# A change to a kernel

A Trainium2 kernel in raw Bass. Each change is traced through the code before it is run; then its result is given, and at the end why.

## The inputs

From the reference program:

~~~python
D_MODEL = 1024
BATCH = 1
SEQ = 512
DEPTH = 1
HEAD_DIM = 64
D_MIX = D_MODEL
GDN_HEADS = (D_MIX // 2) // HEAD_DIM
GDN_WIDTH = GDN_HEADS * HEAD_DIM
SWA_Q_HEADS = (D_MIX - GDN_WIDTH) // HEAD_DIM
SWA_KV_HEADS = 2
SWA_GROUP = SWA_Q_HEADS // SWA_KV_HEADS
SWA_WIDTH = SWA_Q_HEADS * HEAD_DIM
SWA_KV_WIDTH = SWA_KV_HEADS * HEAD_DIM
WINDOW = 128
CONV_WIDTH = 4
CHUNK = 64
D_FF = ((8 * D_MODEL // 3 + 255) // 256) * 256
PROJ_WIDTH = 4 * GDN_WIDTH + 2 * GDN_HEADS + SWA_WIDTH + 2 * SWA_KV_WIDTH
EPS = 1e-6
N_META = 16
N_BRANCH = 4
POOL_WINDOWS = (2, 4, 8, 16)
POOL_GROUP = 64
POOL_W = POOL_GROUP * 4
MLA_HEADS = 8
QK_NOPE = 64
QK_ROPE = 32
V_DIM = 64
Q_RANK = 256
KV_RANK = 128
ROPE_THETA = 10000.0
MLA_W = MLA_HEADS * V_DIM
Q_BLOCK = 128
CONF_W = 256
CONF_K = 31
SC_W = 256
SC_K = 3
IN_W = sum(IN_SPLITS)
_drawn_inputs = setup_inputs
def setup_inputs(seed=0):
    out = dict(first_inputs(seed))
    for name, value in second_inputs(seed + 1).items():
        if name != "x":
            out[name + "_2"] = value
    return out
def setup_inputs(seed=0):
    import zlib
    import numpy as np
    out = dict(_drawn_inputs(seed))
    spreads = {}
    factors = {'q_norm_w': 3.929,
     'k_norm_w': 4.373,
     'gate_bias_2': 8.0,
     'pool_scale_2': 19.297,
     'q_norm_g_2': 8.0,
     'kv_norm_g_2': 8.0,
     'conf_dw_b_2': 6.435,
     'conf_ln_g_2': 23.499,
     'conf_ln_b_2': 50.204,
     'sinks': 4.001}
    for name, (base, spread) in spreads.items():
        noise = np.random.default_rng([zlib.crc32(name.encode()), seed]).standard_normal(out[name].shape)
        drawn = base * np.exp(spread * noise) if base else spread * noise
        out[name] = __import__('jax').numpy.asarray(drawn.astype(out[name].dtype))
    for name, factor in factors.items():
        out[name] = (out[name] * factor).astype(out[name].dtype)
    return out
~~~

## The kernel

This version passes the check below. Parts that the changes do not touch are left out, as marked.

~~~python
from contextlib import ExitStack
import numpy as np
import concourse.bass as bass
from concourse import mybir
F32 = mybir.dt.float32
F32R = mybir.dt.float32r
ALU = mybir.AluOpType
ACT = mybir.ActivationFunctionType
AX = mybir.AxisListType
P = 128
D = 1024
KD = D // P
T = 512
META = 16
TM = T + META
HD = 64
GH = 8
NJ = GH // 2
CH = 64
NC = T // CH
WIN = 128
NB = T // WIN
# ... lines 23 to 45 left out
def shape_constants():
# ... lines 47 to 66 left out
    sel = np.zeros((40, NJ, P))
# ... lines 68 to 97 left out
def program(nc, a, out, known):
    ctx = ExitStack()
    counted, reached = {}, {}
    with ctx:
        sems = {}
        def sem(name):
            if name not in sems:
                sems[name] = ctx.enter_context(nc.semaphore(name))
            return sems[name]
        def signal(stage, *index):
            reached[stage] = reached.get(stage, 0) + 1
            counted[(stage,) + index] = reached[stage]
            return sem(stage), 1
        def done(stage, *index):
            return sem(stage), (known[(stage,) + index] if known else 1)
        def sb(name, width, rows=P):
            return ctx.enter_context(nc.sbuf_tensor(name, [rows, width], F32))
        banks = [ctx.enter_context(nc.psum_tensor(f"bank{i}", [P, 512], F32)) for i in range(8)]
        xT = sb("xT", KD * T)[:, :].rearrange("p (k t) -> p k t", k=KD)
        NS = 3
# ... lines 118 to 128 left out
        with ExitStack() as over:
            wscratch = over.enter_context(nc.sbuf_tensor("wscratch", [P, 4 * PANEL], F32))
        whi = [ctx.enter_context(nc.sbuf_tensor(f"whi{i}", [P, PANEL], F32R)) for i in range(2)]
        wlo = [ctx.enter_context(nc.sbuf_tensor(f"wlo{i}", [P, PANEL], F32R)) for i in range(2)]
        with ExitStack() as over:
            hscratch = over.enter_context(nc.sbuf_tensor("hscratch", [P, 2 * KD * TM], F32))
        hsplit = ctx.enter_context(nc.sbuf_tensor("hsplit", [P, 2 * KD * TM], F32R))
        h_split = hsplit[:, :].rearrange("p (s k t) -> p s k t", s=2, k=KD)
        h_even = hsplit[:, 0:2 * KD * T].rearrange("p (s k t) -> p s k t", s=2, k=KD)
        ARENA = 19960
        with ExitStack() as over:
            arena = over.enter_context(nc.sbuf_tensor("arena", [P, ARENA], F32))
        KA = FFN_PARTS[0][1]
        with ExitStack() as over:
            a_buf = over.enter_context(nc.sbuf_tensor("a_split", [P, 2 * KA * T], F32R))
        act_split = a_buf[:, :].rearrange("p (s k t) -> p s k t", s=2, k=KA)
        ctx.enter_context(nc.sbuf_tensor("ybr_place", [P, 10 * T], F32))
        m_buf = ctx.enter_context(nc.sbuf_tensor("m_split", [P, 2 * KD * T], F32R))
        mix_split = m_buf[:, :].rearrange("p (s k t) -> p s k t", s=2, k=KD)
# ... lines 148 to 150 left out
        def cst(name, rows=P):
            o, w = CONST_W[name]
            return consts[0:rows, o:o + w]
        ident, ones, onesbd = cst("ident"), cst("ones"), cst("onesbd")
# ... lines 155 to 167 left out
        hmeta = small_cut.take(8 * META)
        cA_all = small_cut.take(NC * NJ).rearrange("p (n j) -> p n j", n=NC)
# ... lines 170 to 172 left out
        rq = small_cut.take(NB * GH)
# ... lines 174 to 177 left out
        epsc, eps64, eps96 = small_cut.take(1), small_cut.take(1), small_cut.take(1)
        cols = small_cut.take(128)
        warm = small_cut.take(1)
        A1 = Cut(arena)
        qkv = A1.take(12 * T).rearrange("p (m t) -> p m t", m=12)
        gz = A1.take(NJ * T).rearrange("p (m t) -> p m t", m=NJ)
        sq = A1.take(4 * T).rearrange("p (m t) -> p m t", m=4)
        gates = A1.take(2 * T)
        glog, grow = gates[:, 0:T], gates[:, T:2 * T]
        hsq = [tb[i][:, 0:T] for i in range(2)]
        sacc = acc_buf[:, 0:T]
        row_buf = [A1.take(T) for _ in range(2)]
        base1 = A1.at
# ... lines 191 to 196 left out
        kpad = B2.take(4 * T).rearrange("p (g h t) -> p g h t", g=2, h=2)
# ... lines 198 to 208 left out
        diag = C1b.take(4 * P).rearrange("p (b t) -> p b t", b=4)
        adaacc = [post[:, 0:512], post[:, 512:1024]]
        G1, G2 = Cut(arena, base1), Cut(hscratch)
        by_chunk = lambda t: t.rearrange("p (n c) -> p n c", n=NC)
# ... lines 213 to 215 left out
        gE, gW, gA = ([by_chunk(t[:, j, :]) for j in range(NJ)] for t in (t1_all, t2_all, ta_all))
        spare = [G1.take(T) for _ in range(2)]
        kdq = [G2.take(2 * T).rearrange("p (t c) -> p t c", t=2) for _ in range(NJ)]
        dd = [G2.take(2 * T).rearrange("p (t c) -> p t c", t=2) for _ in range(NJ)]
        a32_flat = [spare[0], spare[1], post[:, 0:T], post[:, T:2 * T]]
# ... lines 221 to 226 stand in the diff
        M2 = Cut(arena, base2)
        q_mla = M2.take(8 * T).rearrange("p (h t) -> p h t", h=8)
        k_mla = M2.take(8 * TM).rearrange("p (h t) -> p h t", h=8)
# ... lines 230 to 234 left out
        mpR = [arena[:, ARENA - (i + 1) * WIN:ARENA - i * WIN] for i in range(2)]
# ... lines 236 to 266 left out
        def w_cols(w, c0, n, k0=0, kn=None):
            kn = kn or w.shape[0] // P - k0
            return w[k0 * P:(k0 + kn) * P, c0:c0 + n].rearrange("(k p) n -> p k n", p=P)
        def panel(name, kn, width, parts, split=True):
# ... lines 271 to 280 left out
        def cols_panel(name, w, c0, n=256):
# ... lines 282 to 299 left out
        for part, (c0, n) in enumerate(FFN_PARTS):
# ... lines 301 to 309 left out
        for name, c0 in seg.items():
# ... lines 311 to 329 left out
        for half in range(2):
# ... lines 331 to 339 left out
        for i, (name, kn, width, parts) in enumerate(panels):
# ... lines 341 to 343 left out
        def W(name):
            i = index_of[name]
            _, kn, width, _ = panels[i]
            return ring[i % NS][:, 0:kn * width].rearrange("p (k n) -> p k n", k=kn)
        def split_of(name):
            _, kn, width, _ = panels[index_of[name]]
# ... lines 350 to 366 left out
        def let_go(*key):
            held.discard(place[key][0])
        def fill(*key):
            return sem(f"bank{place[key][0]}_filled"), 1
        def filled(*key):
            return sem(f"bank{place[key][0]}_filled"), place[key][1]
        def read(*key):
            return sem(f"bank{place[key][0]}_read"), 1
        def copied(*key):
            return sem(f"bank{place[key][0]}_read"), place[key][1]
        def bank(*key):
            return banks[place[key][0]]
        def arrived(name, n=1):
            return sem("ld_" + name), 16 * n
# ... lines 381 to 400 left out
        def splitter(eng, whole, rest):
            at = [0]
            def step(half=None):
# ... lines 404 to 408 left out
                _, kn, width, _ = panels[index_of[name]]
                n = kn * width
                c = slice(n // 2 if half == 1 else 0, n // 2 if half == 0 else n)
                whole_panel, hi, lo = (t[:, c] for t in (ring[index_of[name] % NS], whi[i % 2], wlo[i % 2]))
                if whole:
# ... lines 414 to 416 left out
                    ins = whole(hi, whole_panel)
                    if half != 0:
                        ins.then_inc(*signal("w_hi", name))
                else:
                    eng.wait_ge(*done("w_hi", name))
                    ins = rest(lo, whole_panel, hi.bitcast(F32))
                    if half != 0:
                        ins.then_inc(*signal("w_lo", name))
            return step
# ... lines 426 to 432 stand in the diff
                kn = hi.shape[1]
                for k in range(kn):
# ... lines 435 to 441 stand in the diff
                o = open_tile(pe, "sum" + tag)
                pe.wait_ge(*done("sqsum" + tag, KD - 2))
                for b in range(4):
                    mm(o[:, b:b + 1], sacc[:, b * P:(b + 1) * P], ones[:, 0:1], start=True, stop=False)
                    if b == 0:
                        pe.wait_ge(*done("xsq" + tag, KD - 1))
                    last = mm(o[:, b:b + 1], hsq[1][:, b * P:(b + 1) * P], ones[:, 0:1], start=False, stop=True)
                last.then_inc(*fill("sum" + tag))
            def norm_spread(tag, dg):
                o = open_tile(pe, "spread" + tag)
                pe.wait_ge(*done("diag" + tag))
# ... lines 453 to 455 left out
            def ada_rows(i):
                o = open_tile(pe, "adar", i)
                pe.wait_ge(*done("cs"))
                for h in range(2):
                    pe.wait_ge(*loaded(f"ada{i}{h}"))
# ... lines 461 to 464 left out
            def ada_turn(i):
                o = open_tile(pe, "ada", i)
# ... lines 467 to 469 left out
                last.then_inc(*fill("ada", i))
            def ada(i):
                o = open_tile(pe, "ada", i)
                pe.wait_ge(*done("adaacc", i))
                for c in range(4):
                    last = mm(o[:, c:c + 1], adaacc[i % 2][:, c * P:(c + 1) * P], ones[:, 0:1], start=True, stop=True)
                last.then_inc(*fill("ada", i))
            pe.wait_ge(*arrived("const"))
            pe.wait_ge(*arrived("x", 2))
# ... lines 479 to 488 left out
            pe.wait_ge(*arrived("rows", 20))
# ... lines 490 to 494 left out
            o = open_tile(pe, "spreadmeta")
            pe.wait_ge(*done("diagmeta"))
            mm(o[:, 0:META], ones[0:META, :], rbc[0:META, 0:META], start=True, stop=True).then_inc(*fill("spreadmeta"))
# ... lines 498 to 500 left out
            hx = lambda s, k: h_even[:, s, k, :]
            def first_tiles(name, chunk_ready, parts, order=range(KD)):
                outs = [open_tile(pe, *part[0]) for part in parts]
                pe.wait_ge(*done("w_lo", name))
                hi, lo = split_of(name)
                for at, k in enumerate(order):
                    pe.wait_ge(*chunk_ready(k))
                    for o, (key, c0, n, rhs) in zip(outs, parts):
# ... lines 509 to 511 left out
                        if at == len(order) - 1:
                            last.then_inc(*fill(*key))
# ... lines 514 to 518 left out
            def head_lengths(m):
                if m == 0:
                    length_tile[0] = open_tile(pe, "hsum", hold=True)
                    pe.wait_ge(*arrived("const_rest"))
# ... lines 523 to 527 left out
            for m in range(12):
                if m == 0:
                    first_tiles("qkv0", h_ready("1"), [(("pj", c), P * c, T, hx) for c in range(2)])
                elif m > 1:
                    project(("pj", m), f"qkv{m // 2}", P * (m % 2), P, hx, T, release=m % 2 == 1)
                if m >= 4:
                    head_lengths(m - 4)
                if m >= 5 and m % 2 == 1:
                    ada((m - 5) // 2 + 4)
            project(("ab",), "abk", 0, P, hx, T)
            project(("sk",), "abk", 40, P, hx, T, release=True)
            project(("sv",), "sv", 0, P, hx, T, release=True)
            o = open_tile(pe, "sksum")
# ... lines 541 to 550 stand in the diff
                    if turned == 0:
                        pe.wait_ge(*done("grows"))
                    for n in range(NC):
                        for h in range(2):
                            last = mm(o[h * HD:(h + 1) * HD, n * 64:n * 64 + 40], src[0:r1, n * CH:(n + 1) * CH],
                                      ident[0:r1, r0:r1], start=True, stop=True)
                    last.then_inc(*fill("cols", turned))
            query_tile = open_tile(pe, "sqsum", hold=True)
            def query_lengths(m):
                pe.wait_ge(*done("hsq", 9 + m))
                for b in range(NB):
# ... lines 562 to 580 stand in the diff
                last = tr(o[:, b * P:(b + 1) * P], sv[:, b * P:(b + 1) * P], ident)
            last.then_inc(*fill("vs"))
            def sw_scores(u):
                b, hp = SWU[u]
                k0, wk = (0, WIN) if b == 0 else ((b - 1) * WIN, 2 * WIN)
                if u == 0:
                    pe.wait_ge(*done("kpad"))
                o = open_tile(pe, "ss", u)
                for p in range(2):
                    last = mm(o[:, p * wk:(p + 1) * wk], sq[:, hp, b * WIN:(b + 1) * WIN],
                              kpad[:, hp // 2, p, k0:k0 + wk], start=True, stop=True)
                last.then_inc(*fill("ss", u))
# ... lines 593 to 638 left out
            def turned(name, j, left):
# ... lines 640 to 777 left out
            hx = lambda s, k: h_split[:, s, k, real]
# ... lines 779 to 796 left out
                o = open_tile(pe, "py", m)
# ... lines 798 to 903 left out
            def mix_quarter(x):
# ... lines 905 to 921 left out
                hi, lo = split_of(name)
# ... lines 923 to 955 left out
            for half in range(2):
                fo = [open_tile(pe, "fo", b, half, hold=True) for b in range(4)]
                for kp in range(2):
                    pe.wait_ge(*done("w_lo", f"wo{half}{kp}"))
                    hi, lo = split_of(f"wo{half}{kp}")
# ... lines 961 to 1076 left out
                    nc.gpsimd.tensor_tensor(sacc, sacc, hsq[m % 2], ALU.add).then_inc(*signal("sqsum" + tag, m))
# ... lines 1078 to 1108 left out
        def _(act):
# ... lines 1110 to 1129 left out
            for k in range(KD):
                act.wait_ge(*filled("x", k))
                A(xT[:, k, :], bank("x", k)[:, :], ACT.Copy).then_inc(*read("x", k))
            act.wait_ge(*filled("meta"))
            A(hmeta, bank("meta")[:, 0:8 * META], ACT.Copy).then_inc(*read("meta"))
            def root(tag, out, key, scale, bias):
                act.wait_ge(*filled(*key))
                A(out, bank(*key)[0:out.shape[0], 0:out.shape[1]], ACT.Sqrt, bias=bias, scale=scale).then_inc(*read(*key))
            act.wait_ge(*filled("vec"))
            A(V1[:, :], bank("vec")[:, 0:V1_N], ACT.Copy).then_inc(*signal("v1"))
            A(V2[:, :], bank("vec")[:, P:P + V2_N], ACT.Copy).then_inc(*read("vec"))
            split_hi = splitter(act, lambda hi, src: A(hi, src, ACT.Copy), None)
            def hi_part(stage, index, dst, src):
                A(dst, src, ACT.Copy).then_inc(*signal(stage + "_hi", *index))
            def modulate(tag, scale, shift):
                for k in range(KD + 1):
                    if k < KD:
                        act.wait_ge(*done("xn" + tag, k))
                        A(hpre[:, k, :], hpre[:, k, :], ACT.Identity, scale=scale[:, k:k + 1],
                          bias=modT[:, shift + k:shift + k + 1]).then_inc(*signal("mod" + tag, k))
# ... lines 1150 to 1154 left out
            A(row_buf[1][0:1, :], bank("adar", 3)[0:1, :], ACT.Copy).then_inc(*read("adar", 3))
# ... lines 1156 to 1158 left out
            def conv_in(m):
# ... lines 1160 to 1162 left out
                A(raw[m % 3][:, 3:], bank("pj", m)[:, :], ACT.Copy).then_inc(*read("pj", m))
            def conv_out(m):
                act.wait_ge(*done("conv", m, 3))
                A(qkv[:, m, :], qkv[:, m, :], ACT.Silu).then_inc(*signal("silu", m))
            act.wait_ge(*done("rawpad"))
            def head_square(m):
# ... lines 1169 to 1171 left out
                A(hsq[m % 2], qkv[:, m, :], ACT.Square).then_inc(*signal("hsq", m))
            for m in range(14):
                if m < 12:
                    conv_in(m)
                    if m % 2:
                        split_hi()
                if m >= 2:
# ... lines 1179 to 1184 stand in the diff
            A(row_buf[0][0:40, :], bank("hsum")[0:40, :], ACT.Sqrt, bias=epsc[0:40, :]).then_inc(*read("hsum"))
            act.wait_ge(*filled("sk"))
            A(sk, bank("sk")[:, :], ACT.Copy).then_inc(*read("sk"))
# ... lines 1188 to 1191 left out
            A(sv, bank("sv")[:, :], ACT.Copy).then_inc(*read("sv"))
            split_hi()
            act.wait_ge(*filled("sksum"))
            A(row_buf[1], bank("sksum")[:, :], ACT.Sqrt, bias=epsc, scale=1.0 / HD).then_inc(*read("sksum"))
            act.wait_ge(*copied("ab"))
            A(gate_tmp[0][32:40, :], gate_tmp[3][32:40, :], ACT.Exp, scale=-1.0).then_inc(*signal("egb"))
            act.wait_ge(*arrived("gate", 3))
# ... lines 1199 to 1202 left out
            A(gate_tmp[2][0:8, :], gate_tmp[2][0:8, :], ACT.Ln, bias=1.0).then_inc(*signal("lnabs"))
            for m in range(4):
                act.wait_ge(*filled("sq", m))
                A(sq[:, m, :], bank("sq", m)[:, :], ACT.Copy).then_inc(*read("sq", m))
                if m >= 2:
                    act.wait_ge(*done("sqsum_step", m - 2))
                act.wait_ge(*copied("sq", m))
                A(hsq[(9 + m) % 2], sq[:, m, :], ACT.Square).then_inc(*signal("hsq", 9 + m))
                if m % 2:
                    split_hi()
            colv = cols.rearrange("p (n s j) -> p n s j", n=NC, s=4)
            def decays(j):
                rows0 = by_chunk(bank("rows", j, 0)[:, :])
                if j == 0:
                    act.wait_ge(*copied("cols", 1))
                    A(cA_all, colv[:, :, 0, :], ACT.Exp).then_inc(*signal("cAexp"))
                act.wait_ge(*filled("rows", j, 0))
                act.wait_ge(*done("cBarg", j))
                A(gA[j], rows0, ACT.Exp).then_inc(*signal("gx", j))
                A(eglast[j], rows0[:, :, CH - 1], ACT.Exp).then_inc(*signal("eglast", j))
# ... lines 1223 to 1228 stand in the diff
                for h in range(2):
# ... lines 1230 to 1242 stand in the diff
                b, hp = SWU[u]
                wk = WIN if b == 0 else 2 * WIN
                act.wait_ge(*done("snmax", u))
                if u >= 2:
                    act.wait_ge(*filled("st", u - 2))
                s2 = 2 * (u % 8)
                for p in range(2):
                    A(pr[u % 2][:, p * wk:(p + 1) * wk], sc[u % 2][:, p * wk:(p + 1) * wk], ACT.Exp,
                      bias=snmax[:, s2 + p:s2 + p + 1], accum_out=ssumx[:, s2 + p:s2 + p + 1])\
                        .then_inc(*signal("sexp", u, p))
                A(sesk[:, s2:s2 + 2], sesk[:, s2:s2 + 2], ACT.Exp).then_inc(*signal("sesk", u))
            def sw_copy(u):
# ... lines 1255 to 1260 left out
                A(prT[u % 2][:, 0:n], bank("st", u)[:, 0:n], ACT.Copy).then_inc(*read("st", u))
            def sw_result(u):
                b, hp = SWU[u]
                if hp == 3:
                    act.wait_ge(*filled("so", b))
                    A(sq[:, :, b * WIN:(b + 1) * WIN], bank("so", b)[:, :].rearrange("p (h t) -> p h t", h=4),
                      ACT.Copy).then_inc(*read("so", b))
# ... lines 1268 to 1274 left out
            def move(name, j, dst):
                act.wait_ge(*filled(name, j))
                A(dst, by_chunk(bank(name, j)[:, :]), ACT.Copy).then_inc(*read(name, j))
            act.wait_ge(*done("skn"))
            act.wait_ge(*done("kpad0"))
# ... lines 1280 to 1286 stand in the diff
                    move("tA", j - 1, gA[j - 1])
                window(j)
            for j in range(NJ):
                move("d2", j, gE[j])
                move("d2T", j, by_chunk(dd[j][:, 1, :]))
                window(NJ + 1 + j)
            for j in range(NJ):
                move("d4", j, by_chunk(dd[j][:, 0, :]))
# ... lines 1295 to 1300 left out
            for j in range(NJ):
                window(4 * NJ + 1 + j)
                act.wait_ge(*copied("gz", j))
                A(gz[:, j, :], gz[:, j, :], ACT.Silu).then_inc(*signal("gzs", j))
# ... lines 1305 to 1308 left out
            for j in range(NJ):
                for half in range(2):
                    act.wait_ge(*filled("sol", j, half))
                    A(pairs_of(dd[j])[:, 4 * half:4 * half + 4], bank("sol", j, half)[:, :].rearrange("p (n t c) -> p n t c", n=4, t=2),
                      ACT.Copy).then_inc(*read("sol", j, half))
# ... lines 1314 to 1318 left out
            def head_root():
                act.wait_ge(*filled("osum"))
                A(hss, bank("osum")[:, 0:NB * GH], ACT.Sqrt, bias=epsc, scale=1.0 / HD).then_inc(*read("osum"))
# ... lines 1322 to 1332 left out
            def square_of(tag, m):
                if m == KD - 2:
                    load_sqrt()
                if m >= 3:
                    act.wait_ge(*done("sqsum" + tag, m - 2))
# ... lines 1338 to 1440 left out
            for m in range(2):
                act.wait_ge(*done("cnorm", m))
                A(conf_sum[:, m, :], conf_sum[:, m, :], ACT.Silu, scale=V1[:, V1_ROWS["ln_g"] + m:V1_ROWS["ln_g"] + m + 1],
                  bias=V1[:, V1_ROWS["ln_b"] + m:V1_ROWS["ln_b"] + m + 1]).then_inc(*signal("csilu", m))
# ... lines 1445 to 1550 left out
            for b in range(4):
                final_square(b, 1)
                act.wait_ge(*done("ftot", b))
                A(frs[:, b:b + 1], fss[:, 2 * b:2 * b + 1], ACT.Sqrt, scale=1.0 / D, bias=epsc).then_inc(*signal("froot", b))
        @block.vector
        def _(dve):
            v = nc.vector
            chain = [0]
            def link(ins):
                chain[0] += 1
                ins.then_inc(sem("dve_chain"), 1)
                dve.wait_ge(sem("dve_chain"), chain[0])
# ... lines 1563 to 1568 left out
            v.memset(eps64, EPS * HD)
            v.memset(eps96, EPS * QD).then_inc(*signal("eps"))
            split_lo = splitter(dve, None, lambda lo, src, hi: tt(lo, src, hi, ALU.subtract))
            def lo_part(stage, index, dst, src, hi):
                dve.wait_ge(*done(stage + "_hi", *index))
                tt(dst, src, hi.bitcast(F32), ALU.subtract).then_inc(*signal(stage, *index))
            def spread(tag, dg):
                dve.wait_ge(*(done("root1") if tag == "1" else copied("sum" + tag)))
# ... lines 1577 to 1583 stand in the diff
                acc = adaacc[i % 2]
                for h in range(2):
                    dve.wait_ge(*loaded(f"ada{i}{h}"))
                    w = W(f"ada{i}{h}")
# ... lines 1588 to 1598 left out
            def ada_mod(i):
                dve.wait_ge(*filled("ada", i))
                tt(modT[:, 4 * i:4 * i + 4], bank("ada", i)[:, 0:4], col("b_ada", 4 * i, 4), ALU.add)\
                    .then_inc(*read("ada", i))
            def normed(tag, stage):
                dve.wait_ge(*filled("spread" + tag))
                for k in range(KD):
                    ins = tt(hpre[:, k, :], xT[:, k, :], bank("spread" + tag)[:, :], ALU.mult)
                    ins.then_inc(*signal(stage, k))
# ... lines 1608 to 1613 left out
            def normed_and_rest(tag, weight=None):
                dve.wait_ge(*filled("spread" + tag))
                for k in range(KD + AHEAD):
                    if k < KD:
                        src = bank("spread" + tag)[:, :]
                        ins = (stt(out=hpre[:, k, :], in0=xT[:, k, :], scalar=col(weight, k), in1=src,
                                   op0=ALU.mult, op1=ALU.mult) if weight else
                               tt(hpre[:, k, :], xT[:, k, :], src, ALU.mult))
                        ins.then_inc(*signal("xn" + tag, k))
# ... lines 1623 to 1630 left out
            dve.wait_ge(*arrived("const"))
# ... lines 1632 to 1646 left out
            dve.wait_ge(*copied("ada", 3))
# ... lines 1648 to 1650 left out
            split_lo()
            dve.wait_ge(*copied("meta"))
            hm = hmeta.rearrange("p (k t) -> p k t", k=KD)
            dve.wait_ge(*filled("spreadmeta"))
            dve.wait_ge(*done("v1"))
# ... lines 1656 to 1662 stand in the diff
            v.memset(raw[2][:, 0:3], 0.0).then_inc(*signal("rawpad"))
            def conv4(m):
                dve.wait_ge(*copied("pj", m))
                tap = lambda k: V2[:, 12 * k + m:12 * k + m + 1]
                ts(qkv[:, m, :], raw[m % 3][:, 0:T], tap(0), None, ALU.mult).then_inc(*signal("conv", m, 0))
                for k in range(1, 4):
                    dve.wait_ge(*done("conv", m, k - 1))
                    stt(out=qkv[:, m, :], in0=raw[m % 3][:, k:k + T], scalar=tap(k), in1=qkv[:, m, :],
                        op0=ALU.mult, op1=ALU.add).then_inc(*signal("conv", m, k))
            for m in range(12):
                conv4(m)
                if m % 2:
                    split_lo()
# ... lines 1676 to 1681 left out
            dve.wait_ge(*arrived("gate", 3))
            link(ts(gate_tmp[1][0:8, :], gate_tmp[3][0:8, :], dtb[0:8, :], None, ALU.add))
            stt(out=gate_tmp[2][0:8, :], in0=gate_tmp[1][0:8, :], scalar=-1.0, in1=gate_tmp[1][0:8, :], op0=ALU.mult, op1=ALU.min)\
# ... lines 1685 to 1690 stand in the diff
            ada_sum(9)
            dve.wait_ge(*copied("sksum"))
            link(v.reciprocal(row_buf[1], row_buf[1]))
# ... lines 1694 to 1704 stand in the diff
            link(tt(gate_tmp[1][0:8, :], gate_tmp[1][0:8, :], gate_tmp[2][0:8, :], ALU.add))
# ... lines 1706 to 1712 stand in the diff
            dve.wait_ge(*copied("ada", 9))
            stt(out=modA2, in0=modT[:, 32:40], scalar=1.0, in1=col("norm2", 0, 8), op0=ALU.add, op1=ALU.mult)\
                .then_inc(*signal("modA2"))
            def sw_bias(u):
                b, hp = SWU[u]
                wk = WIN if b == 0 else 2 * WIN
                dve.wait_ge(*filled("ss", u))
                if u >= 2:
                    dve.wait_ge(*done("sexp", u - 2, 1))
                for p in range(2):
                    h = 2 * hp + p
# ... lines 1724 to 1730 stand in the diff
                link(tt(smax[:, s2:s2 + 2], smax[:, s2:s2 + 2], sinks[:, 2 * hp:2 * hp + 2], ALU.max))
                link(ts(snmax[:, s2:s2 + 2], smax[:, s2:s2 + 2], -1.0, None, ALU.mult))
                tt(sesk[:, s2:s2 + 2], sinks[:, 2 * hp:2 * hp + 2], snmax[:, s2:s2 + 2], ALU.add)\
                    .then_inc(*signal("snmax", u))
            def sw_sum(u):
                s2 = 2 * (u % 8)
                dve.wait_ge(*done("sexp", u, 1))
                dve.wait_ge(*done("sesk", u))
                link(tt(sden[:, s2:s2 + 2], ssumx[:, s2:s2 + 2], sesk[:, s2:s2 + 2], ALU.add))
                v.reciprocal(sden[:, s2:s2 + 2], sden[:, s2:s2 + 2]).then_inc(*signal("srec", u))
            def window(u):
                if u == 0:
                    dve.wait_ge(*arrived("alibi"))
# ... lines 1744 to 1747 left out
            over_c = lambda c: c.unsqueeze(2).broadcast_to([P, NC, CH])
            colv = cols.rearrange("p (n s j) -> p n s j", n=NC, s=4)
            mask64 = lambda name: cst(name).unsqueeze(1).broadcast_to([P, NC, CH])
            whole = lambda *key: by_chunk(bank(*key)[:, :])
            def decay_arg(j):
                dve.wait_ge(*filled("rows", j, 0))
                rows0 = whole("rows", j, 0)
                tt(gE[j], rows0, over_c(colv[:, :, 0, j]), ALU.subtract).then_inc(*signal("ediff", j))
                tt(cB[j], rows0[:, :, CH - 1], colv[:, :, 0, j], ALU.subtract).then_inc(*signal("cBarg", j))
                dve.wait_ge(*done("ediff", j))
                tt(gE[j], gE[j], mask64("future"), ALU.add).then_inc(*signal("emask", j))
            def decay_mul(j):
                dve.wait_ge(*copied("rows", j, 0))
                tt(cB[j], cB[j], colv[:, :, 2, j], ALU.mult).then_inc(*signal("cB", j))
                dve.wait_ge(*done("e", j))
                link(tt(gE[j], gE[j], over_c(colv[:, :, 2, j]), ALU.mult))
                dve.wait_ge(*filled("rows", j, 2))
                tt(gW[j], gE[j], whole("rows", j, 2), ALU.mult).then_inc(*signal("w2", j))
                dve.wait_ge(*done("gx", j))
                tt(gA[j], gA[j], whole("rows", j, 2), ALU.mult).then_inc(*read("rows", j, 2))
                tt(gE[j], gE[j], whole("rows", j, 1), ALU.mult).then_inc(*read("rows", j, 1))
            def sides_out(j):
                dve.wait_ge(*filled("kk", j))
                dve.wait_ge(*copied("rows", j, 1))
                tt(gE[j], whole("kk", j), gE[j], ALU.mult).then_inc(*read("kk", j))
                dve.wait_ge(*filled("kq", j))
# ... lines 1774 to 1780 stand in the diff
                tt(by_chunk(qkv[:, 8 + j, :]), whole("vt", j), over_c(colv[:, :, 3, j]), ALU.mult).then_inc(*read("vt", j))
            def gather(name, j, op=ALU.add):
                dve.wait_ge(*filled(name, j))
                tt(inv[j], inv[j], whole(name, j), op).then_inc(*read(name, j))
            dve.wait_ge(*copied("cols", 1))
            decay_arg(0)
            dve.wait_ge(*copied("sqsum"))
            link(v.reciprocal(rq, rq))
            dve.wait_ge(*done("cAexp"))
            link(tt(cA_all, cA_all, colv[:, :, 1, :], ALU.mult))
# ... lines 1791 to 1794 left out
            for j in range(NJ + 1):
                if j < NJ:
                    sides_out(j)
                if j:
                    dve.wait_ge(*copied("tA", j - 1))
                    tt(by_chunk(dd[j - 1][:, 0, :]), gA[j - 1], mask64("m16"), ALU.mult).then_inc(*signal("D", j - 1))
# ... lines 1801 to 1818 left out
            for j in range(NJ):
                dve.wait_ge(*copied("c32", j))
                gather("c64", j, ALU.subtract)
            split_lo()
            split_lo()
            for j in range(NJ):
                q_j = by_chunk(qkv[:, j, :])
                dve.wait_ge(*done("eg", j))
                dve.wait_ge(*done("qe", j))
                for half in range(2):
# ... lines 1829 to 1835 stand in the diff
                v.tensor_copy(t1_all[:, :, (n + 1) * CH:(n + 2) * CH],
                              bank("su", n)[:, 0:NJ * CH].rearrange("p (j c) -> p j c", j=NJ)).then_inc(*read("su", n))
            for j in range(NJ):
                dve.wait_ge(*filled("go", j))
                dve.wait_ge(*done("osq", j))
                v.tensor_copy(qkv[:, j, :], bank("go", j)[:, :]).then_inc(*read("go", j))
            def head_expand():
                dve.wait_ge(*copied("osum"))
                link(v.reciprocal(hrs, hss))
                for j in range(NJ):
                    v.tensor_copy(a32_flat[j].rearrange("p (c d) -> p c d", d=HD),
                                  hrs[:, 8 * j:8 * j + 8].unsqueeze(2).broadcast_to([P, 8, HD])).then_inc(*signal("oexp", j))
# ... lines 1848 to 1852 left out
            def head_gate(j):
                dve.wait_ge(*copied("ospread", j))
                dve.wait_ge(*done("gzs", j))
                tt(qkv[:, j, :], qkv[:, j, :], gz[:, j, :], ALU.mult).then_inc(*signal("mixg", j))
# ... lines 1857 to 1864 left out
            def residual(key, m, gate):
                dve.wait_ge(*filled(*key))
                stt(out=xT[:, m, :], in0=bank(*key)[:, :], scalar=modT[:, gate + m:gate + m + 1], in1=xT[:, m, :],
                    op0=ALU.mult, op1=ALU.add).then_inc(*read(*key))
# ... lines 1869 to 1906 left out
            lo, hi = slice(0, HD), slice(HD, P)
# ... lines 1908 to 1913 left out
            def taps(n):
                for k in range(tap_at[0], min(tap_at[0] + n, CONF_K)):
                    for m in range(2):
# ... lines 1917 to 1921 left out
                        src = conf_in[m][:, META + k:META + k + T]
                        ins = (ts(conf_sum[:, m, :], src, tap, col("conf_b", m), ALU.mult, ALU.add) if k == 0 else
# ... lines 1924 to 1969 left out
            for m in range(2):
                dve.wait_ge(*copied("xv", m, 1))
                acc = cgx[m][:, 0:T]
                for k in range(SC_K):
                    tap = V2[:, V2_ROWS["sc"] + 2 * k + m:V2_ROWS["sc"] + 2 * k + m + 1]
                    src = short_in[m][:, META + k:META + k + T]
# ... lines 1976 to 2079 left out
            for m in range(2, KD):
                for b in range(4):
# ... lines 2082 to 2089 left out
                    if b:
                        ins = tt(mix_sum[m % 2], mix_sum[m % 2], prod[b % 2], ALU.add)
# ... lines 2092 to 2139 left out
~~~

## The check

Each version is built for the chip and then run in the instruction-level simulator with its race detector on. The run must end, and the outputs must be finite and agree with the reference within bounds. A version can fail by a data race, a semaphore race, a deadlock, NaN or inf, wrong values, a read of memory that it has not written, or a refusal by the build. The simulator fills memory that was never written with NaN and refuses most reads of bytes that still belong to an earlier tile.

## Change 1, to the kernel above

~~~diff
--- before.py
+++ after.py
@@ -221,6 +221,8 @@
         inv_flat = [B2.take(T), sacc, glog, grow]
         a32, inv = [by_chunk(t) for t in a32_flat], [by_chunk(t) for t in inv_flat]
         silug = [tb[i][:, 0:T] for i in range(2)]
+        sel_r = m_buf[:, 3 * T:4 * T]
+        rows_r = [a_buf[:, (22 + i) * T:(23 + i) * T] for i in range(2)]
         E2 = Cut(arena)
         ybr = E2.take(10 * T).rearrange("p (k t) -> p k t", k=10)
         base2 = E2.at
@@ -426,7 +428,7 @@
         @block.tensor
         def _(pe):
             mm, tr = nc.tensor.matmul, nc.tensor.transpose
-            def project(key, name, c0, m, rhs, n, release=False):
+            def project(key, name, c0, m, rhs, n, release=False, between={}):
                 o = open_tile(pe, *key)
                 pe.wait_ge(*done("w_lo", name))
                 hi, lo = split_of(name)
@@ -435,7 +437,10 @@
                     for i, (w, s) in enumerate(((hi, 0), (hi, 1), (lo, 0))):
                         last = mm(o[0:m, 0:n], w[:, k, c0:c0 + m], rhs(s, k), start=k + i == 0,
                                   stop=k == kn - 1 and i == 2)
-                last.then_inc(*fill(*key))
+                    if k == kn - 1:
+                        last.then_inc(*fill(*key))
+                    for work, *index in between.get(k, ()):
+                        work(*index)
                 if release:
                     last_tile_of[name] = key
             def norm_stats(tag):
@@ -541,10 +546,13 @@
             pe.wait_ge(*done("hsq", 8))
             mm(o[:, :], onesbd, hsq[0], start=True, stop=True).then_inc(*fill("sksum"))
             def gate_rows(j):
-                for s, (r0, src) in enumerate(((0, glog), (32, glog), (0, grow))):
+                if j == 0:
+                    pe.wait_ge(*done("sel_r"))
+                    pe.wait_ge(*done("rows_r", 0))
+                for s, (r0, src) in enumerate(((0, rows_r[0]), (0, rows_r[1]), (HD, rows_r[0]))):
                     o = open_tile(pe, "rows", j, s)
-                    selj = cst("sel", 40)[r0:r0 + 8, j * P:(j + 1) * P]
-                    mm(o[:, :], selj, src[r0:r0 + 8, :], start=True, stop=True).then_inc(*fill("rows", j, s))
+                    mm(o[:, :], sel_r[r0:r0 + 40, j * P:(j + 1) * P], src[r0:r0 + 40, :], start=True, stop=True)\
+                        .then_inc(*fill("rows", j, s))
             def gate_cols():
                 for turned, (r0, r1, src) in enumerate(((0, 40, glog), (32, 72, grow))):
                     o = open_tile(pe, "cols", turned)
@@ -562,19 +570,15 @@
                     c = (b * 4 + m) * 2
                     last = mm(query_tile[:, c:c + 2], hsq[(9 + m) % 2][:, b * P:(b + 1) * P], cst("two"), start=True, stop=True)
                 last.then_inc(*(fill("sqsum") if m == 3 else signal("sqsum_step", m)))
+            amid_sq = [{}, {3: [(query_lengths, 0)]}, {3: [(query_lengths, 1)]}, {1: [(query_lengths, 2)], 4: [(ada, 8)]}]
+            amid_gz = [{1: [(ada, 9)], 3: [(query_lengths, 3)], 5: [(gate_cols,)], 7: [(gate_rows, 0)]},
+                       {3: [(gate_rows, 1)]}, {1: [(gate_rows, 2)], 7: [(gate_rows, 3)]}, {}]
             for m in range(4):
-                project(("sq", m), f"sq{m // 2}", P * (m % 2), P, hx, T, release=m % 2 == 1)
-                if m >= 2:
-                    query_lengths(m - 2)
-            query_lengths(2)
-            ada(8)
-            ada(9)
-            gate_cols()
-            query_lengths(3)
-            let_go("sqsum")
+                project(("sq", m), f"sq{m // 2}", P * (m % 2), P, hx, T, release=m % 2 == 1, between=amid_sq[m])
             for m in range(4):
-                gate_rows(m)
-                project(("gz", m), f"gz{m // 2}", P * (m % 2), P, hx, T, release=m % 2 == 1)
+                project(("gz", m), f"gz{m // 2}", P * (m % 2), P, hx, T, release=m % 2 == 1, between=amid_gz[m])
+                if m == 0:
+                    let_go("sqsum")
             o = open_tile(pe, "vs")
             pe.wait_ge(*copied("sv"))
             for b in range(NB):
@@ -1179,6 +1183,9 @@
                     conv_out(m - 2)
                 if 3 <= m < 11:
                     head_square(m - 3)
+            act.wait_ge(*arrived("const_rest"))
+            for r0 in (0, HD):
+                A(sel_r[r0:r0 + 40, :], cst("sel", 40), ACT.Copy).then_inc(*signal("sel_r"))
             act.wait_ge(*filled("ab"))
             A(gate_tmp[3][0:40, :], bank("ab")[0:40, :], ACT.Copy).then_inc(*read("ab"))
             act.wait_ge(*filled("hsum"))
@@ -1223,6 +1230,8 @@
                 A(cB[j], cB[j], ACT.Exp).then_inc(*read("rows", j, 0))
                 act.wait_ge(*done("emask", j))
                 A(gE[j], gE[j], ACT.Exp).then_inc(*signal("e", j))
+            act.wait_ge(*filled("sqsum"))
+            A(rq, bank("sqsum")[:, 0:32], ACT.Sqrt, bias=eps64).then_inc(*read("sqsum"))
             for turned in range(2):
                 act.wait_ge(*filled("cols", turned))
                 cps = bank("cols", turned)[:, :].rearrange("p (n s j h) -> p h s n j", n=NC, s=2, h=2)
@@ -1230,13 +1239,15 @@
                     rows = slice(h * HD, (h + 1) * HD)
                     for s2 in range(2):
                         last = A(colv[rows, :, 2 * turned + s2, :], cps[rows, h, s2, :, 0:NJ], ACT.Copy)
-                        last.then_inc(*(read("cols", turned) if h and s2 else signal("cols_part")))
-            act.wait_ge(*filled("sqsum"))
-            A(rq, bank("sqsum")[:, 0:32], ACT.Sqrt, bias=eps64).then_inc(*read("sqsum"))
-            for m in range(4):
-                decays(m)
+                        last.then_inc(*(read("cols", turned) if h and s2 else signal("part")))
+            def gate_out(m):
                 act.wait_ge(*filled("gz", m))
                 A(gz[:, m, :], bank("gz", m)[:, :], ACT.Copy).then_inc(*read("gz", m))
+            gate_out(0)
+            decays(0)
+            for m in range(1, NJ):
+                decays(m)
+                gate_out(m)
             act.wait_ge(*filled("vs"))
             A(vs, bank("vs")[:, :].rearrange("p (b d) -> p b d", b=NB), ACT.Copy).then_inc(*read("vs"))
             def sw_exp(u):
@@ -1280,7 +1291,7 @@
             for g in range(2):
                 for p in range(2):
                     last = A(kpad[p * HD:(p + 1) * HD, g, p, :], sk[g * HD:(g + 1) * HD, :], ACT.Copy)
-                    last.then_inc(*(signal("kpad") if g and p else signal("kpad_part")))
+                    last.then_inc(*(signal("kpad") if g and p else signal("part")))
             for j in range(NJ + 1):
                 if j:
                     act.wait_ge(*done("qe", j - 1))
@@ -1577,7 +1588,7 @@
                 link(v.reciprocal(srstd, sroot))
                 for b in range(4):
                     last = ts(dg[:, b, :], ident, srstd[:, b:b + 1], None, ALU.mult)
-                    last.then_inc(*(signal("diag" + tag) if b == 3 else signal("diag_part" + tag)))
+                    last.then_inc(*(signal("diag" + tag) if b == 3 else signal("part")))
             def ada_sum(i):
                 if i >= 2:
                     dve.wait_ge(*filled("ada", i - 2 if i != 5 else 1))
@@ -1656,7 +1667,7 @@
             for k in range(KD):
                 last = stt(out=hm[:, k, :], in0=hm[:, k, :], scalar=col("pre", k), in1=bank("spreadmeta")[:, 0:META],
                            op0=ALU.mult, op1=ALU.mult)
-                last.then_inc(*(read("spreadmeta") if k == KD - 1 else signal("hmeta", k)))
+                last.then_inc(*(read("spreadmeta") if k == KD - 1 else signal("part")))
             dve.wait_ge(*done("h1", KD - 1))
             for i in range(2):
                 v.memset(raw[i][:, 0:3], 0.0)
@@ -1685,6 +1696,7 @@
                 .then_inc(*signal("nabs"))
             dve.wait_ge(*copied("hsum"))
             link(v.reciprocal(grow[0:40, :], row_buf[0][0:40, :]))
+            v.memset(row_buf[0], 0.0).then_inc(*signal("rows_r0", 0))
             link(ts(grow[0:8, :], grow[0:8, :], float(HD) ** -0.5, None, ALU.mult))
             split_lo()
             split_lo()
@@ -1694,11 +1706,21 @@
             link(tt(wqk, col("qn"), col("kn"), ALU.mult))
             dve.wait_ge(*copied("sk"))
             stt(out=sk, in0=sk, scalar=wqk, in1=row_buf[1], op0=ALU.mult, op1=ALU.mult).then_inc(*signal("skn"))
+            dve.wait_ge(*done("skn"))
+            v.memset(row_buf[1], 0.0).then_inc(*signal("rows_r0", 1))
+            def row_parts(i, src, hi_at, lo_at, r0):
+                dve.wait_ge(*done("rows_r0", i))
+                hi, lo = rows_r[i][hi_at:hi_at + 8, :], rows_r[i][lo_at:lo_at + 8, :]
+                link(v.tensor_copy(hi, src[r0:r0 + 8, :]))
+                return tt(lo, src[r0:r0 + 8, :], hi.bitcast(F32), ALU.subtract)
+            link(row_parts(0, grow, HD, HD + 32, 0))
             dve.wait_ge(*done("egb"))
             link(ts(gate_tmp[0][32:40, :], gate_tmp[0][32:40, :], 1.0, None, ALU.add))
             link(v.reciprocal(gate_tmp[0][32:40, :], gate_tmp[0][32:40, :]))
             link(v.tensor_copy(grow[64:72, :], gate_tmp[0][32:40, :]))
             link(tt(glog[32:40, :], gate_tmp[0][32:40, :], grow[32:40, :], ALU.mult))
+            link(row_parts(1, glog, 32, 0, 32))
+            split_lo()
             dve.wait_ge(*done("lnabs"))
             dve.wait_ge(*done("ealog"))
             link(ts(gate_tmp[1][0:8, :], gate_tmp[1][0:8, :], 0.0, None, ALU.max))
@@ -1706,7 +1728,8 @@
             link(ts(gate_tmp[1][0:8, :], gate_tmp[1][0:8, :], nega[0:8, :], -1.0, ALU.mult, ALU.mult))
             v.tensor_tensor_scan(glog[0:8, :], cst("reset", 8), gate_tmp[1][0:8, :], 0.0, ALU.mult, ALU.add)\
                 .then_inc(*signal("grows"))
-            split_lo()
+            dve.wait_ge(*done("grows"))
+            row_parts(0, glog, 0, 32, 0).then_inc(*signal("rows_r", 0))
             split_lo()
             ada_mod(8)
             ada_mod(9)
@@ -1724,7 +1747,7 @@
                     al = alibi[:, h * 2 * WIN + (2 * WIN - wk):(h + 1) * 2 * WIN]
                     ins = stt(out=sc[u % 2][:, p * wk:(p + 1) * wk], in0=bank("ss", u)[:, p * wk:(p + 1) * wk],
                               scalar=rq[:, b * 8 + h:b * 8 + h + 1], in1=al, op0=ALU.mult, op1=ALU.add)
-                    ins.then_inc(*(read("ss", u) if p else signal("sbias", u)))
+                    ins.then_inc(*(read("ss", u) if p else signal("part")))
                 dve.wait_ge(*copied("ss", u))
                 s2 = 2 * (u % 8)
                 link(v.reduce_max(smax[:, s2:s2 + 2], sc[u % 2][:, 0:2 * wk].rearrange("p (h k) -> p h k", h=2), AX.X))
@@ -1774,7 +1797,7 @@
                 dve.wait_ge(*done("w2", j))
                 tt(by_chunk(kdq[j][:, 1, :]), whole("kq", j), gW[j], ALU.mult).then_inc(*read("kq", j))
                 dve.wait_ge(*filled("kt", j))
-                tt(by_chunk(qkv[:, 4 + j, :]), whole("kt", j), over_c(cA_all[:, :, j]), ALU.mult).then_inc(*signal("kbe", j))
+                tt(by_chunk(qkv[:, 4 + j, :]), whole("kt", j), over_c(cA_all[:, :, j]), ALU.mult).then_inc(*signal("part"))
                 dve.wait_ge(*done("cB", j))
                 tt(by_chunk(kdq[j][:, 0, :]), whole("kt", j), over_c(cB[j]), ALU.mult).then_inc(*read("kt", j))
                 dve.wait_ge(*filled("vt", j))
@@ -1829,7 +1852,7 @@
                     dve.wait_ge(*filled("mq", j, half))
                     part = bank("mq", j, half)[:, :].rearrange("p (n t c) -> p n t c", n=4, t=2)
                     c = slice(4 * half, 4 * half + 4)
-                    tt(gA[j][:, c, :], gA[j][:, c, :], part[:, :, 0, :], ALU.subtract).then_inc(*signal("step_part", j, half))
+                    tt(gA[j][:, c, :], gA[j][:, c, :], part[:, :, 0, :], ALU.subtract).then_inc(*signal("part"))
                     tt(q_j[:, c, :], q_j[:, c, :], part[:, :, 1, :], ALU.subtract).then_inc(*read("mq", j, half))
             for n in range(NC - 1):
                 dve.wait_ge(*filled("su", n))
~~~

### Trace

1. The hunks in order:
- New views: `sel_r = m_buf[:, 3T:4T]` and `rows_r[i] = a_buf[:, (22+i)T:(23+i)T]`, both F32R.
- `project` gains `between`, and its fill increment moves inside the k loop.
- `gate_rows` multiplies `sel_r` by `rows_r` over 40 rows.
- Query lengths, `ada(8)`, `ada(9)`, `gate_cols` and `gate_rows` move inside the `sq` and `gz` projections. `let_go("sqsum")` follows gz 0.
- ACT copies `sel` into `sel_r` twice, roots `sqsum` before `cols`, and interleaves `gate_out` with `decays`.
- Several names that count partial results become the one name `part`.
- DVE zeroes `row_buf` and writes high and low parts through `rows_r`. One `split_lo` moves earlier.

2. Where are the new views? `arena`, `a_split` and then `ybr_place` are each allocated after the previous one is released, so they start at one address. With T=512, A1 takes `qkv` 0..12T, `gz` 12T..16T, `sq` 16T..20T, `gates` 20T..22T, `row_buf` 22T..24T. Thus `rows_r[0]` and `rows_r[1]` are exactly `row_buf[0]` and `row_buf[1]`. The value of KA is left out, so the bound of `a_buf` at 24T cannot be formed here. `m_split` follows `ybr_place` of 10T, so it starts at arena 10T. `sel_r` is then arena 13T..14T, which is `gz[:, 1, :]`, partitions 0..39 and 64..103.

3. Are all `rows_r` rows written? `row_buf[0]` is zeroed after the linked reciprocal has read it. High and low parts of `grow` go to rows 64..71 and 96..103, those of `glog[0:8]` to 0..7 and 32..39. In `rows_r[1]`, the high part is at 32..39 and the low part at 0..7. `row_buf[1]` is zeroed after `done("skn")`, the last reader. Rows 8..31 and 72..95 are zero. The 40-row selection therefore adds high and low parts, provided `sel` repeats its rows at 0 and 32, which the old code used through `r0:r0 + 8`. The final `tt` increments `rows_r`, and the earlier writes are linked on DVE. PE waits on that value, and this closes.

4. Is `sel_r` complete before its first read? Both ACT copies increment `sel_r`. `counted` keeps the last value, so `done("sel_r")` is 2, and `arrived("const_rest")` precedes the copies. PE waits before rows 0. The initial values are ordered.

5. Can `part` be met by different increments? ACT and DVE both raise it, but no printed line waits on it. Left-out lines could hold a wait on one of the old names, but none is seen. No semaphore race follows.

6. Does the interleaving block? `query_lengths(0)` in sq 1 at k=3 needs hsq 9, which comes from sq 0. ACT's square for m=2 needs `sqsum_step` 0, already issued there. `query_lengths(2)` in sq 3 at k=1 needs sq 2, which is filled. In gz 0, the lengths of m=3 at k=3 fill `sqsum` before `gate_cols` at k=5, matching ACT's order of root and then cols. Fill of gz 0 precedes rows 0, matching `gate_out(0)` before `decays(0)`. The printed waits show no cycle.

7. How long must `sel_r` live? The PE order is: gz 0 with rows 0 at k=7; gz 1 with rows 1 at k=3; gz 2 with rows 2 at k=1 and rows 3 at k=7; gz 3 with nothing. The last `sel_r` read is therefore rows 3, after gz 2's fill.

8. When does ACT write arena 13T..14T? The loop runs `decays(1)` and then `gate_out(1)`, which does `act.wait_ge(*filled("gz", 1))` and `A(gz[:, 1, :], bank("gz", 1)[:, :], ...)`. Partitions 0..127 are overwritten, including all of `sel_r`. Does anything before it imply that rows 2 and rows 3 have finished? `filled("gz", 1)` fires at gz 1's last matmul, before gz 2 is opened. `decays(1)` waits on rows 1,0, `cBarg` 1 and `emask` 1. Those come from `decay_arg(1)`, which reads rows 1,0 and `cols`. None of these follows a matmul of rows 2 or rows 3.

9. Does the other direction hold, with PE waiting for ACT? `gate_rows(2)` has no wait of its own, because the waits are under `if j == 0`. `open_tile` may wait for a bank's earlier tile, and its body is left out. Such a wait could at most put the matmul after the overwrite, never before it. By the printed lines, rows 2 reads `sel_r` columns 2P..3P while ACT may write the same bytes. The engines are independent and ordered only by semaphores, as the Trainium skill's architecture overview states. Were the overlap at gz 3 instead, `filled("gz", 3)` would come after all the rows matmuls on PE. At gz 1 it does not.

10. Do `row_buf` or `rows_r` show the same fault? Their last PE reads are in gz 2, and no printed later writer comes before them. The `glog` and `grow` reuse as `inv` is not affected by these reads. Nothing further is found there.

11. Weighing: the sharing of `sel_r` with `gz[:, 1, :]` is present on every schedule. The write by `gate_out(1)` and the reads by `gate_rows(2)` have no edge between them in the printed code, so the race detector should report them before outputs are compared. A build refusal through the size of `a_split` remains a smaller possibility. The forecast is a data race between ACT's gate copy and PE's selection read.

Verdict before the run: it fails with a data race (chance of passing: 5 in 100).

### Result

The version read memory that it had not written, or went out of bounds.

~~~text
RuntimeError: Attempt to read data for sbuf tensor a_split (id: 26) accessed memory that's potentially conflicting with
  - arena (line 140, 
~~~

## Trying a fix

The message says that a read through `a_split` met bytes still belonging to `arena` (line 140); it is cut after that. Steps 2 and 3 place `rows_r[i]` on `row_buf[i]`, at 22T and 23T. The change zeroes them by `v.memset(row_buf[i], 0.0)`, through `arena`. `row_parts` rewrites only rows 0..7 and 32..39, and for `rows_r[0]` also 64..71 and 96..103. Each 40-row matmul also reads rows 8..31 or 72..95, which `arena` still owns. The zeros must therefore be written through `rows_r`; a copy in place keeps F32R as the output type, as `row_parts` does. `sel_r` is written whole through `m_split`, but steps 8 and 9 hold: `gate_out(1)` may overwrite it before rows 2 and 3. At 5T it lies on `gz[:, 3, :]`, written after the last selection read.

~~~diff
--- before.py
+++ after.py
@@ -222,5 +222,5 @@
         a32, inv = [by_chunk(t) for t in a32_flat], [by_chunk(t) for t in inv_flat]
         silug = [tb[i][:, 0:T] for i in range(2)]
-        sel_r = m_buf[:, 3 * T:4 * T]
+        sel_r = m_buf[:, 5 * T:6 * T]
         rows_r = [a_buf[:, (22 + i) * T:(23 + i) * T] for i in range(2)]
         E2 = Cut(arena)
@@ -1697,5 +1697,6 @@
             dve.wait_ge(*copied("hsum"))
             link(v.reciprocal(grow[0:40, :], row_buf[0][0:40, :]))
-            v.memset(row_buf[0], 0.0).then_inc(*signal("rows_r0", 0))
+            link(v.memset(row_buf[0], 0.0))
+            v.tensor_copy(rows_r[0], row_buf[0]).then_inc(*signal("rows_r0", 0))
             link(ts(grow[0:8, :], grow[0:8, :], float(HD) ** -0.5, None, ALU.mult))
             split_lo()
@@ -1708,5 +1709,6 @@
             stt(out=sk, in0=sk, scalar=wqk, in1=row_buf[1], op0=ALU.mult, op1=ALU.mult).then_inc(*signal("skn"))
             dve.wait_ge(*done("skn"))
-            v.memset(row_buf[1], 0.0).then_inc(*signal("rows_r0", 1))
+            link(v.memset(row_buf[1], 0.0))
+            v.tensor_copy(rows_r[1], row_buf[1]).then_inc(*signal("rows_r0", 1))
             def row_parts(i, src, hi_at, lo_at, r0):
                 dve.wait_ge(*done("rows_r0", i))
~~~

All 128 rows of both views are now written through `a_split` before the parts land, and the linked memset supplies defined zeros. `filled("gz", 3)` comes after rows 3 on PE, so the moved `sel_r` survives its last read. Space and semaphore targets stay consistent. What remains is an unseen user of arena 15T..16T, a placement of `m_split` other than 10T, or a later fault hidden by this stop, such as the grow subtraction with inputs at partitions 0 and 64. Chance of passing: 70 in 100.

The patched version passed the check.

The run confirms that the patched lines together pass; it was not on a chip, and no hunk was tested alone. The copies rewrite zeros already in place, so for the reported fault the patch only quiets the check: the bytes that the matmuls read are the same. The `sel_r` move does change the program, since it removes the overlap with `gz[:, 1, :]`. The price is two more DVE copies. "written whole" is false: `sel_r` gets rows 0..39 and 64..103. `row_parts(0, grow, ...)` still subtracts inputs starting at partitions 0 and 64.

## Why change 1 failed

The deciding rule comes from the check: bytes belong to the tensor they were written under. The earlier kernel was protected because it read eight-row slices of `glog` and `grow` under the `arena` name, which had written them.

On a chip these zeros would be in place: same bytes, with `rows_r0` and `rows_r` ordering memset, parts and matmul. For this fault only the checker objects (not run).

The trace in hindsight. Step 3 went wrong. It asked "Are all `rows_r` rows written?" and closed on "Rows 8..31 and 72..95 are zero", which settles the value and not the tensor that wrote it. Step 2 had already placed both names on the same bytes. Comparing the tensor of the memset with that of `src[r0:r0 + 40, :]` would have shown the refusal before the run. Step 10 then repeated that nothing further was found at these buffers.

Steps 7 to 9 describe a separate hazard, the overwriting of `sel_r`. No run shows it, and the patched version moves `sel_r` away from that slice. Step 11 ranked it first, although `gate_rows(0)` in gz 0 reads `rows_r` earlier and on every schedule.

To carry over. When a change lays a view over a buffer through a second tensor name, check for every row of the read that its last write, zero fill included, went through that same tensor, and not only that the bytes hold the right value.
